# A change to a kernel

A Trainium2 kernel in raw Bass. Each change is traced through the code before it is run; then its result is given, and at the end why.

## The inputs

From the reference program:

~~~python
D_MODEL = 2048
BATCH = 1
SEQ = 256
DEPTH = 1
POOL_WINDOWS = (2, 4, 8, 16)
POOL_GROUPS = 4
POOL_WIDTH = D_MODEL // 2
POOL_GROUP_DIM = POOL_WIDTH // POOL_GROUPS
GLA_HEADS = 4
GLA_KEY_DIM = D_MODEL // 2
GLA_VALUE_DIM = D_MODEL
GLA_HEAD_K = GLA_KEY_DIM // GLA_HEADS
GLA_HEAD_V = GLA_VALUE_DIM // GLA_HEADS
GLA_GATE_RANK = 16
GLA_GATE_TAU = 16.0
GLA_CHUNK = 64
D_FF = -(-8 * D_MODEL // (3 * 256)) * 256
N_BRANCHES = 2
EPS = 1e-6
IN_SIZES = (POOL_WIDTH, GLA_KEY_DIM, GLA_KEY_DIM, GLA_VALUE_DIM, GLA_GATE_RANK, GLA_VALUE_DIM, N_BRANCHES * D_MODEL)
D_IN = sum(IN_SIZES)
DEPTH_2 = 2
MEM_TOKENS = 256
ROPE_THETA = 10000.0
Q_BLOCK = 128
MLA_HEADS = D_MODEL // 256
QK_NOPE_DIM = 128
QK_ROPE_DIM = 64
QK_HEAD_DIM = QK_NOPE_DIM + QK_ROPE_DIM
V_HEAD_DIM = 128
Q_LORA_RANK = D_MODEL // 4
KV_LORA_RANK = D_MODEL // 8
MLA_WIDTH = MLA_HEADS * V_HEAD_DIM
CONV_WIDTH = D_MODEL // 4
CONV_K = 3
MEM_HEADS = 4
MEM_HEAD_DIM = D_MODEL // 16
def setup_inputs(seed=0):
    out = dict(first_inputs(seed))
    for name, value in second_inputs(seed + 1).items():
        if name != "x":
            out[name + "_2"] = value
    return out
def setup_inputs(seed=0):
    import zlib
    import numpy as np
    out = dict(_drawn_inputs(seed))
    spreads = {}
    factors = {'b_branch_gates': 8.0,
     'q_norm_g_2': 8.0,
     'kv_norm_g_2': 8.0,
     'mem_norm_g_2': 8.0,
     'post_norm_g_2': 3.627}
    for name, (base, spread) in spreads.items():
        noise = np.random.default_rng([zlib.crc32(name.encode()), seed]).standard_normal(out[name].shape)
        drawn = base * np.exp(spread * noise) if base else spread * noise
        out[name] = __import__('jax').numpy.asarray(drawn.astype(out[name].dtype))
    for name, factor in factors.items():
        out[name] = (out[name] * factor).astype(out[name].dtype)
    return out
~~~

## The kernel

This version passes the check below. Parts that the changes do not touch are left out, as marked.

~~~python
from contextlib import ExitStack
import numpy as np
import concourse.bass as bass
from concourse import mybir
F32 = mybir.dt.float32
F32R = mybir.dt.float32r
I32 = mybir.dt.int32
ACT = mybir.ActivationFunctionType
ALU = mybir.AluOpType
AX = mybir.AxisListType
T = 256
DM = 2048
KD = DM // 128
DFF = 5632
EPS = 1e-6
NRAW, NSPLIT, AHEAD = 6, 4, 3
# ... lines 17 to 52 left out
class Queues:
# ... lines 54 to 64 left out
    def put(self, engine, stage, fn, waits, by=1):
        sem = self.sem(stage)
        need = {}
        for w in waits:
            if w is not None:
# ... lines 70 to 74 left out
        self.count[stage] += by
        fn(self.engines[engine]).then_inc(sem, by)
        return stage, self.count[stage]
    def pe(self, fn, *waits, stage="pe_bg"):
        return self.put("tensor", stage, fn, waits)
    def dve(self, fn, *waits, stage="dve_bg"):
        return self.put("vector", stage, fn, waits)
    def act(self, fn, *waits, stage="act_bg"):
        return self.put("scalar", stage, fn, waits)
    def pool(self, fn, *waits, stage="pool"):
        return self.put("gpsimd", stage, fn, waits)
    def dma(self, stage, out, in_, *waits):
        return self.put("sync", stage, lambda e: e.dma_start(out, in_), waits, by=16)
class Halves:
    def __init__(self, h, l):
        self.h, self.l, self.ready, self.read = h, l, {}, None
# ... lines 91 to 95 left out
def turns(n):
    for _ in range(n):
        yield
def build(nc, a, cst, cpool, gains, out):
    with ExitStack() as ctx:
# ... lines 101 to 114 left out
        RA, RB, RC = 68, 100, 132
        def halves(name, nk, off_h, off_l):
            return Halves(at(name + "h", [128, nk, T], off_h, F32R), at(name + "l", [128, nk, T], off_l, F32R))
        pm = [ctx.enter_context(nc.psum_tensor(f"pm{i}", [128, 2, 512], F32)) for i in range(2)]
# ... lines 119 to 122 left out
        done = {}
        def acquire(*banks):
            for b in banks:
                if b not in busy:
                    busy.add(b)
# ... lines 128 to 133 left out
        def stat(n):
            cols[0] += n
            return st[:, cols[0] - n:cols[0]]
        gens = []
        def spawn(g):
            gens.append(g)
        def pump():
            for g in list(gens):
                try:
                    next(g)
                except StopIteration:
                    gens.remove(g)
        def until(cond):
            n = 0
            while not cond():
                assert gens and n < 20000, "nothing left to wait for"
                pump()
                n += 1
        def gcol(name, i):
            o = GAINS[name][0] + i
            return gain[:, o:o + 1]
        t_c = [q.dma("d_c0", ident[:, :], cst[:, C_ID:C_ID + 128])]
# ... lines 156 to 171 stand in the diff
            yield from turns(lead)
            def evacuate(p):
                b, i, n, t = p
# ... lines 175 to 182 stand in the diff
                    if pending:
                        evacuate(pending)
                        pending = None
                    yield
                def run(e, i=i, n=n, b=b):
                    for j in range(n):
                        for half in range(2):
                            o = j * T + half * 128
                            ins = e.transpose(pb[b][:, o:o + 128], src(i + j, half), ident[:, :])
                    return ins
                t = q.pe(run, t_c[0], *bank_free[b], *toks(i), *(toks(i + 1) if n == 2 else ()), stage="pe_t")
                if pending:
                    evacuate(pending)
                pending = (b, i, n, t)
                if after is not None:
# ... lines 198 to 200 left out
        def copy_transposed(src, toks, nft, dst, put, free=(), after=None):
            yield from turns(2)
            for i in range(0, nft, 2):
                n = min(2, nft - i)
                while (b := acquire(6, 7)) is None:
# ... lines 206 to 212 left out
                t = q.pe(run, t_c[0], *bank_free[b], *toks, stage="pe_t")
                yield
                view = pb[b][:, 0:n * T].rearrange("p (n t) -> p n t", t=T)
                c = q.act(lambda e, i=i, n=n, view=view: e.activation(dst(i, n), view, ACT.Copy), t, *free)
# ... lines 217 to 220 left out
        def rstd(parts, n, toks, into):
            width = parts[1]
            s = parts[0]
            if n > 1:
                r = stat(2)
                t = q.dve(lambda e: e.tensor_reduce(r, s.rearrange("p (h c) -> p h c", h=2), AX.X, ALU.add), *toks)
                s2, toks = r, (t,)
            else:
                s2 = s
            v = stat(2)
            t = q.dve(lambda e: e.tensor_scalar(v, s2, 1.0 / width, EPS, ALU.mult, ALU.add), *toks)
            return q.pool(lambda e: e.tensor_tensor(into, v, neg_half, ALU.pow), t, t_nh)
        junk_t = [None]
        def squares(src, ssout, *toks):
# ... lines 235 to 237 left out
            junk_t[0] = q.act(lambda e: e.activation(junk[:, 0:n], src, ACT.Square, accum_out=ssout),
                              *toks, junk_t[0])
# ... lines 240 to 243 left out
        def load(j):
            g, kts = slabs[j]
            r = raw[j % NRAW][:, 0:len(kts) * g.n].rearrange("p (k n) -> p k n", n=g.n)
            free = split_done[j - NRAW] if j >= NRAW else None
            o = 0
            for ap, w in g.cols:
                loads[j] = q.dma(f"d_w{j % NRAW}", r[:, :, o:o + w],
                                 ap[kts[0] * 128:(kts[-1] + 1) * 128, :].rearrange("(k p) n -> p k n", p=128), free)
                o += w
        def emit_split(j):
# ... lines 254 to 256 left out
            free = pe_done[j - NSPLIT] if j >= NSPLIT else None
            if g.gain is None:
                th = q.act(lambda e: e.activation(h[:, 0:n], r[:, 0:n], ACT.Copy), loads[j], free, stage="act_w")
                tl = q.dve(lambda e: e.tensor_tensor(l[:, 0:n], r[:, 0:n], h[:, 0:n].bitcast(F32), ALU.subtract),
                           th, stage="dve_w")
            else:
                for i, k in enumerate(kts):
                    s = slice(i * g.n, (i + 1) * g.n)
                    th = q.act(lambda e, s=s, k=k: e.activation(h[:, s], r[:, s], ACT.Copy, scale=gcol(g.gain, k)),
                               loads[j], free, t_gain, stage="act_w")
                for i, k in enumerate(kts):
                    s = slice(i * g.n, (i + 1) * g.n)
                    tl = q.dve(lambda e, s=s, k=k: e.scalar_tensor_tensor(
                        l[:, s], r[:, s], gcol(g.gain, k), h[:, s].bitcast(F32), ALU.mult, ALU.subtract),
                        th, t_gain, stage="dve_w")
            split_done.append(tl)
            if j + NRAW < len(slabs):
                load(j + NRAW)
        def stream(groups):
            for g in groups:
                for i in range(0, len(g.kts), g.per):
# ... lines 278 to 283 stand in the diff
            pump()
            n, pair = 0, 0
            for g in groups:
                until(lambda: pm_free[pair] is not None)
                acc, free = pm[pair], pm_free[pair]
                pm_free[pair] = None
                first, last = g.kts[0], g.kts[-1]
                for i in range(0, len(g.kts), g.per):
                    kts = g.kts[i:i + g.per]
                    while len(split_done) <= min(n + AHEAD, len(slabs) - 1):
                        emit_split(len(split_done))
                    h, l = wh[n % NSPLIT], wl[n % NSPLIT]
                    for m, k in enumerate(kts):
                        until(lambda: k in g.act.ready)
                        def run(e, k=k, m=m, h=h, l=l):
                            s = slice(m * g.n, (m + 1) * g.n)
                            for half in range(2):
                                t = slice(half * 128, half * 128 + 128)
                                o = acc[:, half, 0:g.n]
                                e.matmul(o, g.act.h[:, k, t], h[:, s], start=(k == first), stop=False)
                                e.matmul(o, g.act.h[:, k, t], l[:, s], start=False, stop=False)
                                ins = e.matmul(o, g.act.l[:, k, t], h[:, s], start=False, stop=(k == last))
                            return ins
                        tok = q.pe(run, split_done[n], g.act.ready[k], *free, stage="pe_w")
                        free = ()
                        pump()
                    pe_done.append(tok)
                    n += 1
                g.act.read = tok
                for act in g.renews:
                    act.ready.clear()
                def finish(g=g, acc=acc, tok=tok, pair=pair):
# ... lines 316 to 329 stand in the diff
        hT = halves("hT", 16, RA, RA + 16)
        rs1 = stat(2)
        ss1 = stat(8)
        def start():
            toks = []
            g = transposes(lambda ft, half: X0[:, half, ft * 128:(ft + 1) * 128], lambda ft: (t_x[ft // 4],), 16, hT, 0,
                           "mix_pre", lead=0, after=lambda t: done.update(x0T=t))
            for i, _ in enumerate(g):
                if i < 8:
                    half, c = i // 4, i % 4
                    toks.append(squares(X0[:, half, c * 512:(c + 1) * 512], ss1[:, half * 4 + c:half * 4 + c + 1], t_x[c]))
                yield
            done["x0sq"] = toks[-1]
            done["rs1"] = rstd((ss1, DM), 4, toks, rs1)
        spawn(start())
# ... lines 345 to 350 left out
        paT = halves("paT", 8, RC + 32, RC + 40)
        def fin_p(c):
            def fin(acc, tok, free_now):
# ... lines 354 to 356 left out
                for half in range(2):
                    t = q.act(lambda e, half=half: e.activation(
                        p_tm[:, half, c * 512:(c + 1) * 512], acc[:, half, :], ACT.Copy, scale=rs1[:, half:half + 1]),
                        tok, done["rs1"])
                free_now(t)
                yield from turns(2)
                for i in range(2):
                    ft0 = 4 * c + 2 * i
                    while (b := acquire(4, 5)) is None:
                        yield
                    def run(e, ft0=ft0, b=b):
                        for j in range(2):
                            for h in range(2):
                                ins = e.matmul(pb[b][:, j * T:(j + 1) * T], p_tm[:, h, (ft0 + j) * 128:(ft0 + j + 1) * 128],
                                               poolM[:, h, ft0 // 2, :], start=(h == 0), stop=(h == 1))
                        return ins
                    t1 = q.pe(run, t, done["pm"], *bank_free[b])
                    yield
                    t2 = q.dve(lambda e, ft0=ft0, b=b: e.tensor_copy(
                        dT[:, ft0:ft0 + 2, :], pb[b][:, :].rearrange("p (n t) -> p n t", t=T)), t1)
                    def run2(e, ft0=ft0, b=b):
                        for j in range(2):
                            for h in range(2):
                                ins = e.matmul(pb[b][:, j * T:(j + 1) * T], wpool[:, ft0 + h, j * 128:(j + 1) * 128],
                                               dT[:, ft0 + h, :], start=(h == 0), stop=(h == 1))
                        return ins
                    yield from turns(2)
                    t3 = q.pe(run2, t2, done["wp"])
# ... lines 385 to 391 stand in the diff
            return fin
        la = at("la", [128, 2, 1024], RB + 8)
        laH = at("laH", [128, 2, 1024], RB, F32R)
        laL = at("laL", [128, 2, 1024], RB + 8, F32R)
        latmp = at("latmp", [128, 4, 512], RB + 24)
        wgu = at("wgu", [17, 1024], 214.5)
        glr = at("glr", [128, 2, 16], 219.5)
        glrT = at("glrT", [32, T], 218.5)
        def constants():
            done["pm"] = q.dma("d_pm", poolM[:, :, :, :].rearrange("p a g t -> p (a g t)"), cpool)
            yield from turns(4)
            done["wp"] = q.dma("d_wp", wpool[:, :, :], a["w_pool"][0].rearrange("g (c p) d -> p (g c) d", p=128))
            yield from turns(4)
            q.dma("d_wgu", wgu[0:16, :], a["w_gate_up"][0])
            done["wgu"] = q.dma("d_wgu", wgu[16:17, :], a["b_gate"])
            yield
            q.dma("d_cm", cM0[:, :], cst[:, C_M:C_M + 1536])
            t = q.dma("d_cm", cMask[:, :], cst[:, C_MASK:C_MASK + 448])
            yield from turns(4)
# ... lines 411 to 413 left out
        def fin_g(acc, tok, free_now):
            while "rs1" not in done:
                yield
            for half in range(2):
                t = q.act(lambda e, half=half: e.activation(glr[:, half, :], acc[:, half, 0:16], ACT.Copy,
                                                            scale=rs1[:, half:half + 1]), tok, done["rs1"])
            free_now(t)
            yield from turns(2)
            while (b := acquire(6, 7)) is None:
# ... lines 423 to 427 left out
            t = q.pe(run, t, t_c[0], *bank_free[b], stage="pe_t")
# ... lines 429 to 431 left out
            yield from turns(2)
            tl = []
            for i in range(4):
                half, c = i // 2, i % 2
                while (b := acquire(4, 5)) is None:
# ... lines 437 to 444 left out
                t3 = q.dve(lambda e, lo=lo, tm=tm, b=b: e.scalar_tensor_tensor(tm, lo, -2.0, pb[b][:, :],
                                                                               ALU.mult, ALU.add), t2)
                release(b, t3)
                yield
                t4 = q.act(lambda e, tm=tm: e.activation(tm, tm, ACT.Exp, scale=-1.0), t3)
# ... lines 450 to 456 left out
            while 7 not in paT.ready:
                yield
            yield from turns(2)
            parts = []
            for i, (lo, tm, t2, t5) in enumerate(ends):
                parts.append((lo, i // 2, slice((i % 2) * 512, (i % 2) * 512 + 512), q.dve(
                    lambda e: e.tensor_tensor(lo, lo, tm, ALU.subtract), t2, t5)))
                yield
            yield from turns(2)
            th = []
            for lo, half, cs, t6 in parts:
                th.append(q.act(lambda e: e.activation(laH[:, half, cs], lo, ACT.Copy), t6, done["pool_pe"]))
                yield
            yield from turns(2)
            for (lo, half, cs, _), t7 in zip(parts, th):
                t8 = q.dve(lambda e: e.tensor_tensor(laL[:, half, cs], lo, laH[:, half, cs].bitcast(F32), ALU.subtract), t7)
# ... lines 473 to 478 left out
        class Heads:
            read = None
            ready = {}
# ... lines 482 to 489 left out
        oT.ready = {}
# ... lines 491 to 498 left out
        def take4():
            for i in range(4):
                if ring4_free[i] is not None:
# ... lines 502 to 505 left out
        def fin_qk(h):
            def fin(acc, tok, free_now):
                while done["head"] < h - 2 or (s := take4()) is None:
# ... lines 509 to 511 left out
                for half in range(2):
                    t = q.act(lambda e, half=half: e.activation(S[:, half, :], acc[:, half, :], ACT.Copy,
                                                                scale=rs1[:, half:half + 1]), tok, done["rs1"], *f)
# ... lines 515 to 517 left out
                def put(ft, c, tr):
                    hin[h, "q" if ft < 2 else "k"] = c
                    last.append(tr)
                yield from copy_transposed(lambda ft, half: S[:, half, ft * 128:(ft + 1) * 128], (t,), 4,
                                           lambda i, n: (HQ if i == 0 else HK)[h][:, :, :], put, free=w)
                ring4_free[s[0]] = (last[-1],)
            return fin
        def fin_v(h):
            def fin(acc, tok, free_now):
                for half in range(2):
                    t = q.act(lambda e, half=half: e.activation(HV[h][:, half, :], acc[:, half, :], ACT.Copy,
                                                                scale=rs1[:, half:half + 1]), tok, done["rs1"],
# ... lines 530 to 533 left out
                spawn(head(h))
            return fin
        rsil = {}
        def fin_r(h):
            def fin(acc, tok, free_now):
                while (s := take4()) is None:
                    yield
                i, f = s
                for half in range(2):
                    t = q.act(lambda e, half=half: e.activation(ring4[i][:, half, :], acc[:, half, :], ACT.Silu,
                                                                scale=rs1[:, half:half + 1]), tok, *f)
# ... lines 545 to 551 left out
        def head(h):
# ... lines 553 to 559 left out
            def decay_exp(b, ft, half, lo, t1):
                ts = slice(half * 128, half * 128 + 128)
# ... lines 562 to 580 left out
            for l, m in enumerate((*LEVELS, 128)):
                v = E[:, :, l, :].rearrange("p f (b s m) -> p f b s m", s=2, m=m)
                for s, src, key in ((0, K, "k"), (1, Q, "q")):
                    sv = src[:, :, :].rearrange("p f (b s m) -> p f b s m", s=2, m=m)
                    for f in range(2):
                        tx = q.dve(lambda e, v=v, sv=sv, s=s, f=f: e.tensor_tensor(
                            v[:, f, :, s, :], v[:, f, :, s, :], sv[:, f, :, s, :], ALU.mult), te, hin[h, key])
                if l % 2 == 1:
                    yield
            yield from turns(2)
            while (b2 := acquire(6, 7)) is None:
                yield
            def levels(e, half, b):
                ts = slice(half * 128, half * 128 + 128)
# ... lines 595 to 599 left out
            def blocks(e):
                for half in range(2):
                    ts = slice(half * 128, half * 128 + 128)
# ... lines 603 to 611 left out
            tc = q.dve(lambda e: e.tensor_scalar(AT[:, 2, :], pb[b2][:, 256:384], 1.0 / 16.0, None, ALU.mult), tb,
                       done["at_free"])
            ta = []
            for half in range(2):
                ta.append(q.dve(lambda e: e.scalar_tensor_tensor(
                    AT[:, half, :], pb[b2][:, half * 128:half * 128 + 128], 1.0 / 16.0, ident[:, :], ALU.mult, ALU.mult),
# ... lines 618 to 620 left out
            for half in range(2):
                tm.append(q.dve(lambda e: e.tensor_tensor(TMP[:, half, :], pb[4 + half][:, 0:448], cMask[:, :], ALU.mult),
                                tl[half], done["cM"], done.get("tmp")))
                fr[4 + half] = (tm[half],)
            for l, m in enumerate(LEVELS):
                for half in range(2):
                    v = AT[:, half, :].rearrange("p (b s m) -> p b s m", s=2, m=m)[:, :, 1, :]
                    ta[half] = q.dve(lambda e: e.tensor_tensor(
                        v, v, TMP[:, half, l * 64:l * 64 + 64].rearrange("p (b m) -> p b m", m=m), ALU.add),
# ... lines 630 to 633 left out
            yield from turns(2)
            osq = stat(2)
            ors = stat(2)
# ... lines 637 to 648 left out
            for half, tok in ((0, to0), (1, to)):
                po = pb[4 + half]
                ts2 = squares(po[:, :], osq[:, half:half + 1], tok)
                v1, r1 = stat(1), ors[:, half:half + 1]
                t = q.dve(lambda e: e.tensor_scalar(v1, osq[:, half:half + 1], 1.0 / 512, EPS, ALU.mult, ALU.add), ts2)
                t = q.pool(lambda e: e.tensor_tensor(r1, v1, neg_half[:, 0:1], ALU.pow), t)
                yield
                t = q.dve(lambda e: e.scalar_tensor_tensor(
                    R[:, half, :], po[:, :], r1, R[:, half, :], ALU.mult, ALU.mult), t, rt)
# ... lines 658 to 667 left out
            oT_h.ready = {}
            lastt = []
            yield from transposes(lambda ft, half: R[:, half, ft * 128:(ft + 1) * 128], lambda ft: on, 4, oT_h, 0,
                                  "gla", 0, free=(to,), after=lastt.append)
            ring4_free[ri] = (lastt[-1],)
            for k in range(4):
                oT.ready[h * 4 + k] = oT_h.ready[k]
# ... lines 675 to 681 left out
        def load_bias(n, *w):
            if n < 8:
                c, br = n // 2, n % 2
                bi_in[n] = q.dma(f"d_bi{n % 2}", BI[n % 2][:, :],
                                 b_br[br:br + 1, c * 512:(c + 1) * 512].broadcast_to([128, 512]), *w)
        def biases():
            yield from turns(60)
# ... lines 689 to 692 left out
        def fin_gate(c, br):
# ... lines 694 to 696 left out
            def fin(acc, tok, free_now):
                bt = bi_in[n]
                while (s := take4()) is None:
# ... lines 700 to 702 left out
                for half in range(2):
                    t = q.dve(lambda e, half=half: e.scalar_tensor_tensor(
                        G[:, half, :], acc[:, half, :], rs1[:, half:half + 1], BI[i][:, :], ALU.mult, ALU.add), tok, bt, *f)
                free_now(t)
                yield from turns(2)
# ... lines 708 to 712 left out
        def fin_branch(c, br):
            def fin(acc, tok, free_now):
# ... lines 715 to 718 left out
                t = q.dve(lambda e: e.tensor_tensor(G[:, :, :], acc[:, :, :], G[:, :, :], ALU.mult), tok, tg)
# ... lines 720 to 726 left out
                t = q.dve(lambda e: e.tensor_tensor(G0[:, :, :], G0[:, :, :], G[:, :, :], ALU.add), t, done["ga", c])
                ring4_free[r] = (t,)
                lastt = []
                yield
                yield from transposes(lambda ft, half: G0[:, half, ft * 128:(ft + 1) * 128], lambda ft: (t,), 4, mixT,
                                      4 * c, free=(done["gla_end"],), after=lastt.append, lead=3)
                ring4_free[r0] = (lastt[-1],)
                done["mix", c] = lastt[-1]
            return fin
        X = at("X", [128, 2, DM], RC)
        WO = at("WO", [128, 2, DM], RC + 16)
        BC = at("BC", [128, DM], RC + 32)
        MEM = at("MEM", [128, 2, DM], RC + 40)
        memT = halves("memT", 16, RA, RA + 16)
# ... lines 741 to 746 stand in the diff
                while not bct():
                    yield
# ... lines 749 to 754 stand in the diff
                free_now(t)
                done[tag, c] = (t, w[-1])
                yield
            return fin
# ... lines 759 to 772 stand in the diff
                o = out.rearrange("b (h p) d -> p (b h) d", p=128)
                for c in range(4):
                    add(c)
                    for half in range(2):
                        done["out"] = q.dma("d_out", o[:, half, c * 512:(c + 1) * 512],
# ... lines 778 to 789 stand in the diff
                                      sq_next[:, half * 4 + c:half * 4 + c + 1], txs[c, half]))
            done["rs", tag] = rstd((sq_next, DM), 4, sq, rs_next)
            done["xT", tag] = (lastt[-1], sq[-1])
        ssw, ss2, rs2 = stat(8), stat(8), stat(2)
        def bcast(name, dst, src, *w):
            done[name] = q.dma("d_bc", dst[:, :], src.broadcast_to([128, DM]), *w)
        def reload_x(w):
            for c in range(4):
                yield from turns(3)
                t = q.dma("d_x", X[:, :, c * 512:(c + 1) * 512], x_in[:, :, c * 512:(c + 1) * 512], *w)
            done["X"] = t
        def mem_prep():
            while ("mix", 3) not in done:
                yield
            yield from turns(8)
# ... lines 805 to 808 left out
            for c in range(4):
                yield from turns(3)
                tm.append(q.dma(f"d_m{c}", MEM[:, :, c * 512:(c + 1) * 512], m_in[:, :, c * 512:(c + 1) * 512], *w))
            spawn(reload_x(w))
            yield from turns(6)
            sq = []
            i = 0
            for _ in transposes(lambda ft, half: MEM[:, half, ft * 128:(ft + 1) * 128], lambda ft: (tm[ft // 4],), 16, memT, 0,
                                free=(hT.read,), lead=2):
# ... lines 818 to 822 left out
            done["rsm"] = rstd((ssm, DM), 4, sq, rsm)
        ssm, rsm = stat(8), stat(2)
        MST = [at(f"mst{i}", [128, 2, 512], 188 + 4 * i) for i in range(2)]
        def fin_mk(l):
            def fin(acc, tok, free_now):
# ... lines 828 to 830 left out
                for half in range(2):
                    t = q.act(lambda e, half=half: e.activation(S[:, half, :], acc[:, half, :], ACT.Copy,
                                                                scale=rsm[:, half:half + 1]), tok, done["rsm"])
                free_now(t)
                def put(ft, c, tr):
# ... lines 836 to 839 left out
        def fin_mv(l):
            def fin(acc, tok, free_now):
                while "rsm" not in done:
                    yield
                for half in range(2):
                    t = q.act(lambda e, half=half: e.activation(mv[l][:, half, :], acc[:, half, :], ACT.Copy,
                                                                scale=rsm[:, half:half + 1]), tok, done["rsm"])
# ... lines 847 to 850 left out
        facc = at("facc", [128, 2, DM], RC + 16)
# ... lines 852 to 854 left out
        BC2 = at("BC2", [128, DM], RA + 24)
        ssf, ss3, rs3 = stat(8), stat(8), stat(2)
        fhold = {}
        def take2(free_list):
            for i in range(len(free_list)):
                if free_list[i] is not None:
# ... lines 861 to 865 left out
        def fin_fgate(c):
            def fin(acc, tok, free_now):
                while (s := take2(fst_free)) is None or ("rs", "wo1") not in done:
                    yield
                i, f = s
                for half in range(2):
                    t = q.act(lambda e, half=half: e.activation(FST[i][:, half, :], acc[:, half, :], ACT.Silu,
                                                                scale=rs2[:, half:half + 1]), tok, done["rs", "wo1"], *f)
# ... lines 874 to 877 left out
        def fin_fup(c, part, kt0):
            def fin(acc, tok, free_now):
# ... lines 880 to 883 left out
                for half in range(2):
                    t = q.dve(lambda e, half=half: e.scalar_tensor_tensor(
                        S[:, half, :], acc[:, half, :], rs2[:, half:half + 1], S[:, half, :], ALU.mult, ALU.mult), tok, tg)
# ... lines 887 to 889 left out
                dst = fT[part % 2]
                if kt0 == 0:
                    dst.ready.clear()
                    dst.free = dst.read
                yield from transposes(lambda ft, half: S[:, half, ft * 128:(ft + 1) * 128], lambda ft: (t,), 4, dst, kt0,
                                      free=(dst.free, memT.read, done["xT", "wo1"][1]), after=lastt.append)
                fst_free[i] = (lastt[-1],)
            return fin
        def fin_down(part, c):
            def fin(acc, tok, free_now):
                cs = slice(c * 512, (c + 1) * 512)
                if part == 0:
                    t = q.act(lambda e: e.activation(facc[:, :, cs], acc[:, :, :], ACT.Copy), tok,
                              *done["xT", "wo1"])
                else:
                    t = q.dve(lambda e: e.tensor_tensor(facc[:, :, cs], acc[:, :, :], facc[:, :, cs], ALU.add),
                              tok, done["facc", c])
                free_now(t)
                done["facc", c] = t
                if part == 2 and c == 0:
                    bcast("bc2", BC2, a["norm_ffn_post"], memT.read, done["xT", "wo1"][1])
                if part == 3:
                    w = []
# ... lines 913 to 918 stand in the diff
                    done["ffn", c] = (t, w[-1])
                yield
            return fin
        xT3 = halves("xT3", 16, RB, RB + 16)
        yT = halves("yT", 16, RA, RA + 16)
        qlT = halves("qlT", 4, RA + 8, RA + 24)
        kvT = halves("kvT", 2, RA + 6, RA + 22)
        qT = at("qT", [128, 8, T], RC + 16)
        qTr = at("qTr", [128, 4, T], RC + 24)
        kT = at("kT", [128, 8, T], RC + 28)
        vt = at("vt", [128, 2, 8, 128], RC + 36)
        gates = [at(f"gt{i}", [128, 2, 512], RC + 44 + 4 * i) for i in range(4)]
# ... lines 931 to 940 left out
        WO2 = at("WO2", [128, 2, DM], RC + 16)
        BC3 = at("BC3", [128, DM], RC + 36)
        ang = [at(f"ang{i}", [128, 2, 32], 11.5 + 0.0) for i in range(1)]
        posi = at("posi", [128, 2], 222.625, I32)
        def rope_tables():
# ... lines 946 to 949 left out
            for h in range(2):
                tp = q.dma("d_pos", posi[:, h:h + 1], a["positions_2"][0:1, h * 128:(h + 1) * 128].rearrange("a p -> p a"), *w)
            tp = q.dma("d_pos", invf[:, :], cst[:, C_INV:C_INV + 32], *w)
            yield
            pf = stat(2)
# ... lines 955 to 957 left out
            for h in range(2):
                t = q.dve(lambda e, h=h: e.tensor_scalar(an[:, h, :], invf[:, :], pf[:, h:h + 1], None, ALU.mult), t0, *w)
# ... lines 960 to 964 left out
            step(lambda e: e.tensor_scalar(n, an, 1.0 / TWO_PI, big, ALU.mult, ALU.add))
            step(lambda e: e.tensor_scalar(n, n, -big, None, ALU.add))
            step(lambda e: e.tensor_scalar(nh, n, big2, None, ALU.add))
            step(lambda e: e.tensor_scalar(nh, nh, -big2, None, ALU.add))
            step(lambda e: e.tensor_tensor(nl, n, nh, ALU.subtract))
# ... lines 970 to 972 left out
            for bits in (8, 18, 29, 48):
                c = float(np.floor(rest * 2.0 ** bits + 0.5) / 2.0 ** bits) if bits < 48 else float(np.float32(rest))
                rest -= c
                for m in (nh, nl):
                    step(lambda e, c=c, m=m, s=(an if first else r): e.scalar_tensor_tensor(
                        r, m, -c, s, ALU.mult, ALU.add))
# ... lines 979 to 984 left out
            step(lambda e: e.tensor_scalar(r, r, TWO_PI / 4, None, ALU.add))
            step(lambda e: e.tensor_scalar(mk, r, pi, None, ALU.is_gt))
            step(lambda e: e.scalar_tensor_tensor(r, mk, -TWO_PI, r, ALU.mult, ALU.add))
# ... lines 988 to 993 left out
        def rope(src, dst, heads, toks, free):
            x1, x2 = src
            d1, d2 = dst
# ... lines 997 to 1000 left out
            w = (*toks, *done["rope"], done["rope_free"])
            q.dve(lambda e: e.tensor_tensor(v[0], x1, cb, ALU.mult), *w)
            t1 = q.dve(lambda e: e.tensor_tensor(v[1], x2, sb_, ALU.mult))
            q.dve(lambda e: e.tensor_tensor(v[2], x2, cb, ALU.mult))
            t2 = q.dve(lambda e: e.tensor_tensor(v[3], x1, sb_, ALU.mult))
            q.dve(lambda e: e.tensor_tensor(d1, v[0], v[1], ALU.subtract), t1, *free)
            t = q.dve(lambda e: e.tensor_tensor(d2, v[2], v[3], ALU.add), t2)
# ... lines 1008 to 1011 left out
        def layer(l):
            src_tag = "ffn" if l == 0 else "lay0"
# ... lines 1014 to 1020 left out
            ssq, rsq, sskv, rskv = stat(2), stat(2), stat(2), stat(2)
# ... lines 1022 to 1029 left out
            def fin_ql(acc, tok, free_now):
                while not need_rs() or (s := take_s2()) is None:
# ... lines 1032 to 1034 left out
                for half in range(2):
                    t = q.act(lambda e, half=half: e.activation(S[:, half, :], acc[:, half, :], ACT.Copy,
                                                                scale=rs[:, half:half + 1]), tok, rs_tok(), *f, *prior())
                free_now(t)
                w = [squares(S[:, half, :], ssq[:, half:half + 1], t) for half in range(2)]
                ent["rsq"] = rstd((ssq, 512), 1, w, rsq)
                yield
                lt = []
                yield from transposes(lambda ft, half: S[:, half, ft * 128:(ft + 1) * 128], lambda ft: (t,), 4, qlT, 0,
                                      f"q{l}", 0, free=prior(), after=lt.append)
                s2_free[i] = (lt[-1], w[-1])
            def fin_kv(acc, tok, free_now):
                while not need_rs() or "rope" not in done or (s := take_s2()) is None:
# ... lines 1048 to 1050 left out
                for half in range(2):
                    t = q.act(lambda e, half=half: e.activation(S[:, half, 0:320], acc[:, half, 0:320], ACT.Copy,
                                                                scale=rs[:, half:half + 1]), tok, rs_tok(), *f, *prior())
                free_now(t)
                w = [squares(S[:, half, 0:256], sskv[:, half:half + 1], t) for half in range(2)]
                ent["rskv"] = rstd((sskv, 256), 1, w, rskv)
                kp = S[:, :, 256:320].rearrange("p h (o d) -> p h o d", o=1)
                kd = kpd[:, :, 0:64].rearrange("p h (o d) -> p h o d", o=1)
                tr = rope((kp[:, :, :, 0:32], kp[:, :, :, 32:64]), (kd[:, :, :, 0:32], kd[:, :, :, 32:64]), 1, (t,),
                          (done.get("kpd_free"),))
                tr = q.dve(lambda e: e.tensor_copy(kpd[:, :, 64:128], kpd[:, :, 0:64]), tr)
                yield
                lt = []
                yield from transposes(lambda ft, half: S[:, half, ft * 128:(ft + 1) * 128], lambda ft: (t,), 2, kvT, 0,
                                      f"kv{l}", 0, free=prior(), after=lt.append)
                s2_free[i] = (lt[-1], w[-1], tr)
# ... lines 1067 to 1069 left out
                yield from copy_transposed(lambda ft, half: kpd[:, half, :], (tr,), 1,
                                           lambda i, n: kpeT[:, :].rearrange("p (o t) -> p o t", o=1), put,
                                           free=(done.get("att_end"),))
            def fin_qm(acc, tok, free_now):
                while not need_rs() or (s := take_s2()) is None:
# ... lines 1075 to 1077 left out
                for half in range(2):
                    t = q.act(lambda e, half=half: e.activation(S[:, half, :], acc[:, half, :], ACT.Copy,
                                                                scale=rs[:, half:half + 1]), tok, rs_tok(), *f, *prior())
# ... lines 1081 to 1085 left out
                yield from copy_transposed(lambda ft, half: S[:, half, ft * 128:(ft + 1) * 128], (t,), 4,
                                           lambda i, n: qmT[:, i:i + n, :], put, free=prior())
                s2_free[i] = (lt[-1],)
                spawn(mem_heads())
            def fin_gt(g):
                def fin(acc, tok, free_now):
                    while not need_rs():
                        yield
                    for half in range(2):
                        t = q.act(lambda e, half=half: e.activation(gates[g][:, half, :], acc[:, half, :], ACT.Silu,
                                                                    scale=rs[:, half:half + 1]), tok, rs_tok(), *prior(),
# ... lines 1097 to 1101 left out
            def attend(lane, scores, keys, v, scale, gate_ap, gate_key, kt, extra):
# ... lines 1103 to 1105 left out
                busy.add(bank)
# ... lines 1107 to 1119 left out
                t2 = q.dve(lambda e: e.tensor_scalar(nb, mx, -scale, None, ALU.mult), t2)
                yield
                for qh in range(2):
                    t3 = q.act(lambda e, qh=qh: e.activation(P[:, qh, :], pb[bank][:, qh * T:qh * T + T], ACT.Exp,
                                                             bias=nb[:, qh:qh + 1], scale=scale,
                                                             accum_out=ls[:, qh:qh + 1]), t2, par_p[lane], *extra)
                yield from turns(2)
                t4 = q.dve(lambda e: e.reciprocal(rl, ls), t3)
                while (b := acquire(6, 7)) is None:
# ... lines 1129 to 1135 left out
                t5 = q.pe(turn, t3, *bank_free[b], stage="pe_t")
# ... lines 1137 to 1140 left out
                yield from turns(2)
# ... lines 1142 to 1152 left out
                for qh in range(2):
                    t8 = q.dve(lambda e, qh=qh: e.scalar_tensor_tensor(
                        ys[:, qh, :], pb[bank][:, qh * 128:qh * 128 + 128], rl[:, qh:qh + 1], gate_ap[:, qh, :],
                        ALU.mult, ALU.mult), t7, t4, t5, ent[gate_key])
# ... lines 1157 to 1159 left out
                yield from transposes(lambda ft, half: ys[:, half, :], lambda ft: (t8,), 1, yT, kt,
                                      free=(kvT.read if kt in (6, 7) else None,), after=lt.append)
                par_p[lane] = lt[-1]
                return t7, t8
            def mem_heads():
                while ("mkT", l) not in done or ("mv", l) not in done:
                    yield
                def one(lane):
                    for h in (lane, lane + 2):
                        hs = slice(h * 128, h * 128 + 128)
                        e7, e8 = yield from attend(
                            lane, [(lambda qh, h=h: qmT[:, h, qh * 128:qh * 128 + 128], mkT[l][:, h, :])],
                            (ent["qm", h], done["mkT", l], done["mv", l]),
                            lambda kk, hs=hs: mv[l][:, kk, hs], 128.0 ** -0.5, gates[3][:, :, hs], ("gate", 3), 12 + h,
# ... lines 1174 to 1177 left out
                spawn(one(0))
                spawn(one(1))
                return
                yield
            def fin_uq(j):
                def fin(acc, tok, free_now):
                    while "rsq" not in ent or done["ropeo_free"] is None or (s := take_s2()) is None:
# ... lines 1185 to 1188 left out
                    for half in range(2):
                        t = q.act(lambda e, half=half: e.activation(S[:, half, :], acc[:, half, 0:384], ACT.Copy,
                                                                    scale=rsq[:, half:half + 1]), tok, ent["rsq"], *f)
# ... lines 1192 to 1194 left out
                    tr = rope((sv[:, :, :, 128:160], sv[:, :, :, 160:192]), (rv[:, :, :, 0:32], rv[:, :, :, 32:64]), 2,
# ... lines 1196 to 1201 left out
                    yield from copy_transposed(lambda ft, half: S[:, half, ft * 192:ft * 192 + 128], (t,), 2,
                                               lambda i, n: qT[:, 2 * j:2 * j + 2, :], put, free=prior())
# ... lines 1204 to 1206 left out
                    yield from copy_transposed(lambda ft, half: rope_o[:, half, :], (tr,), 1,
                                               lambda i, n: qTr[:, j:j + 1, :], put2, free=prior())
                    s2_free[i] = (lt[-1], tr)
                return fin
            def fin_ukv(j):
                def fin(acc, tok, free_now):
                    while "rskv" not in ent or (s := take_s2()) is None:
# ... lines 1214 to 1218 left out
                    for half in range(2):
                        av = acc[:, half, :].rearrange("p (h d) -> p h d", h=2)
                        t = q.act(lambda e, half=half, av=av: e.activation(
                            S[:, half, 0:256].rearrange("p (h d) -> p h d", h=2), av[:, :, 0:128], ACT.Copy,
                            scale=rskv[:, half:half + 1]), tok, ent["rskv"], *f)
                        t2 = q.act(lambda e, half=half, av=av: e.activation(
                            vt[:, half, 2 * j:2 * j + 2, :], av[:, :, 128:256], ACT.Copy,
                            scale=rskv[:, half:half + 1]), *prior())
# ... lines 1227 to 1233 left out
                    yield from copy_transposed(lambda ft, half: S[:, half, ft * 128:ft * 128 + 128], (t,), 2,
                                               lambda i, n: kT[:, 2 * j:2 * j + 2, :], put,
                                               free=(ent["mem_end", 0], ent["mem_end", 1], *prior()))
                    s2_free[i] = (lt[-1],)
                    ent["heads"] = 2 * j + 2
                    if j == 0:
                        spawn(heads(0))
                        spawn(heads(1))
                return fin
            def heads(lane):
                for h in range(lane, 8, 2):
                    while ent["heads"] <= h or "kpe" not in ent:
                        yield
                    hs = slice((h % 4) * 128, (h % 4) * 128 + 128)
                    r = slice(64 * (h % 2), 64 * (h % 2) + 64)
                    e7, e8 = yield from attend(
# ... lines 1250 to 1252 left out
                        lambda kk, h=h: vt[:, kk, h, :], 192.0 ** -0.5, gates[h // 4][:, :, hs], ("gate", h // 4), h, ())
# ... lines 1254 to 1259 left out
            def fin_gc(acc, tok, free_now):
# ... lines 1261 to 1263 left out
                for half in range(2):
                    t = q.act(lambda e, half=half: e.activation(S2[i][:, half, :], acc[:, half, :], ACT.Copy,
                                                                scale=rs[:, half:half + 1]), tok, rs_tok(), *f)
# ... lines 1267 to 1364 left out
        groups.append(G(hT, w_in, o_g, 16, fin_g, per=16))
# ... lines 1366 to 1470 left out
~~~

## The check

Each version is built for the chip and then run in the instruction-level simulator with its race detector on. The run must end, and the outputs must be finite and agree with the reference within bounds. A version can fail by a data race, a semaphore race, a deadlock, NaN or inf, wrong values, a read of memory that it has not written, or a refusal by the build. The simulator fills memory that was never written with NaN and refuses most reads of bytes that still belong to an earlier tile.

## Change 1, to the kernel above

~~~diff
--- before.py
+++ after.py
@@ -156,16 +156,21 @@
         def split(ps_view, dst, kt0, n, gname, gi, toks):
             if gname is None:
                 h = q.act(lambda e: e.activation(dst.h[:, kt0:kt0 + n, :], ps_view, ACT.Copy), *toks, stage="act_h")
-                return q.dve(lambda e: e.tensor_tensor(dst.l[:, kt0:kt0 + n, :], ps_view,
-                                                       dst.h[:, kt0:kt0 + n, :].bitcast(F32), ALU.subtract),
-                             h, stage="dve_l")
+                l = q.dve(lambda e: e.tensor_tensor(dst.l[:, kt0:kt0 + n, :], ps_view,
+                                                    dst.h[:, kt0:kt0 + n, :].bitcast(F32), ALU.subtract),
+                          h, stage="dve_l")
+                for j in range(n):
+                    dst.ready[kt0 + j] = l
+                return l
+            hs = []
             for j in range(n):
-                h = q.act(lambda e, j=j: e.activation(dst.h[:, kt0 + j, :], ps_view[:, j, :], ACT.Copy,
-                                                      scale=gcol(gname, gi + j)), *toks, t_gain, stage="act_h")
+                hs.append(q.act(lambda e, j=j: e.activation(dst.h[:, kt0 + j, :], ps_view[:, j, :], ACT.Copy,
+                                                      scale=gcol(gname, gi + j)), *toks, t_gain, stage="act_h"))
             for j in range(n):
                 l = q.dve(lambda e, j=j: e.scalar_tensor_tensor(
                     dst.l[:, kt0 + j, :], ps_view[:, j, :], gcol(gname, gi + j),
-                    dst.h[:, kt0 + j, :].bitcast(F32), ALU.mult, ALU.subtract), h, t_gain, stage="dve_l")
+                    dst.h[:, kt0 + j, :].bitcast(F32), ALU.mult, ALU.subtract), hs[j], t_gain, stage="dve_l")
+                dst.ready[kt0 + j] = l
             return l
         def transposes(src, toks, nft, dst, kt0, gname=None, gi=0, free=(), after=None, lead=2):
             pending = None
@@ -175,8 +180,6 @@
                 view = pb[b][:, 0:n * T].rearrange("p (n t) -> p n t", t=T)
                 l = split(view, dst, kt0 + i, n, gname, gi + i, (t, *free))
                 release(b, l)
-                for j in range(n):
-                    dst.ready[kt0 + i + j] = l
             for i in range(0, nft, 2):
                 n = min(2, nft - i)
                 while (b := acquire(6, 7)) is None:
@@ -278,6 +281,8 @@
                     slabs.append((g, g.kts[i:i + g.per]))
             for j in range(NRAW):
                 load(j)
+                if j < 3:
+                    load_x(j + 1)
             for f in late_loads:
                 spawn(f())
             pump()
@@ -316,14 +321,19 @@
                     def free_now(*toks):
                         pm_free[pair] = toks
                     yield from g.fin(acc, tok, free_now)
-                spawn(finish())
+                f = finish()
+                if next(f, done) is not done:
+                    spawn(f)
                 pair = 1 - pair
             while gens:
                 pump()
         late_loads = []
         x_in = a["x"].rearrange("b (h p) d -> p (b h) d", p=128)
         X0 = at("x0", [128, 2, DM], RC)
-        t_x = [q.dma(f"d_xc{c}", X0[:, :, c * 512:(c + 1) * 512], x_in[:, :, c * 512:(c + 1) * 512]) for c in range(4)]
+        t_x = []
+        def load_x(c):
+            t_x.append(q.dma(f"d_xc{c}", X0[:, :, c * 512:(c + 1) * 512], x_in[:, :, c * 512:(c + 1) * 512]))
+        load_x(0)
         t_gain = q.dma("d_g", gain[:, :], gains)
         neg_half = stat(2)
         t_nh = q.pool(lambda e: e.memset(neg_half, -0.5))
@@ -385,7 +395,6 @@
                     yield
                     l = split(pb[b][:, :].rearrange("p (n t) -> p n t", t=T), paT, ft0, 2, "pool", ft0, (t3,))
                     release(b, l)
-                    paT.ready[ft0] = paT.ready[ft0 + 1] = l
                     done["pool_pe"] = t3
                     done["pool_dve"] = l
                     yield
@@ -741,6 +750,9 @@
         mkT = [at(f"mkT{l}", [128, 4, T], 200 + 8 * l) for l in range(2)]
         mv = [at(f"mv{l}", [128, 2, 512], 204 + 8 * l) for l in range(2)]
         x2T = halves("x2T", 16, RB, RB + 16)
+        def root(ssq, tok):
+            r = stat(2)
+            return r, rstd((ssq, DM), 4, [tok], r)
         def fin_out(c, WOt, BCt, bct, ssq, tag, prior=()):
             def fin(acc, tok, free_now):
                 w = []
@@ -749,6 +761,8 @@
                 for half in range(2):
                     w.append(squares(acc[:, half, :], ssq[:, half * 4 + c:half * 4 + c + 1], tok))
                 cs = slice(c * 512, (c + 1) * 512)
+                if c == 3:
+                    done["r", tag] = root(ssq, w[-1])
                 for half in range(2):
                     t = q.dve(lambda e, half=half: e.tensor_tensor(WOt[:, half, cs], acc[:, half, :], BCt[:, cs], ALU.mult),
                               *w, bct(), *[p() for p in prior])
@@ -759,14 +773,16 @@
         def residual(tag, WOt, Xt, ssq, xt, dstT, gname, sq_next, rs_next, free, out_dma=False):
             while any((tag, c) not in done for c in range(4)) or (tag == "wo1" and "X" not in done):
                 yield
-            r = stat(2)
-            tr = rstd((ssq, DM), 4, [done[tag, 3][1]], r)
+            r, tr = done["r", tag]
             txs = {}
             sq = []
-            def add(c):
-                cs = slice(c * 512, (c + 1) * 512)
-                for half in range(2):
-                    txs[c, half] = q.dve(lambda e, half=half: e.scalar_tensor_tensor(
+            def add(c, pieces=1):
+                for i in range(pieces):
+                    w = 512 // pieces
+                    add_piece(c, slice(c * 512 + i * w, c * 512 + (i + 1) * w), i)
+            def add_piece(c, cs, i):
+                for half in range(2):
+                    txs[c, half, i] = txs[c, half] = q.dve(lambda e, half=half: e.scalar_tensor_tensor(
                         Xt[:, half, cs], WOt[:, half, cs], r[:, half:half + 1], Xt[:, half, cs], ALU.mult, ALU.add),
                         tr, done[tag, c][0], xt())
             if out_dma:
@@ -778,12 +794,13 @@
                                             Xt[:, half, c * 512:(c + 1) * 512], txs[c, half])
                 return
             lastt = []
-            add(0)
+            yield from turns(4 if tag == "wo1" else 0)
+            add(0, 2)
             for c in range(4):
                 if c < 3:
                     add(c + 1)
                 yield from transposes(lambda ft, half: Xt[:, half, (4 * c + ft) * 128:(4 * c + ft + 1) * 128],
-                                      lambda ft: (txs[c, 0], txs[c, 1]), 4, dstT, 4 * c, gname, 4 * c, free=free(),
+                                      lambda ft: (txs[c, 0, 0], txs[c, 1, 0]) if ft < 2 and c == 0 else (txs[c, 0], txs[c, 1]), 4, dstT, 4 * c, gname, 4 * c, free=free(),
                                       after=lastt.append, lead=0)
                 for half in range(2):
                     sq.append(squares(Xt[:, half, c * 512:(c + 1) * 512],
@@ -913,6 +930,8 @@
                     yield
                     for half in range(2):
                         w.append(squares(facc[:, half, cs], ssf[:, half * 4 + c:half * 4 + c + 1], t))
+                    if c == 3:
+                        done["r", "ffn"] = root(ssf, w[-1])
                     for half in range(2):
                         t = q.dve(lambda e, half=half: e.tensor_tensor(facc[:, half, cs], facc[:, half, cs], BC2[:, cs],
                                                                        ALU.mult), *w, done["bc2"])
~~~

### Trace

1. Hunks in order.
- a. `split`: sets `dst.ready` itself; each gained low half waits on `hs[j]`, not the last `h`. PSUM `pb[b]`, stages `act_h`, `dve_l`.
- b. `evacuate`: the `ready` loop is removed.
- c. `stream`: `load_x(j + 1)` follows `load(j)` for j = 0, 1, 2.
- d. `finish`: first step runs at once; spawned only if it yields.
- e. `t_x` is filled by `load_x`; semaphores `d_xc0..3`, buffer `X0`.
- f. `fin_p`: the `paT.ready` line is removed.
- g, h. `root`; `fin_out` computes `done["r", tag]` at c == 3.
- i. `residual` reads `done["r", tag]`; `add` gains pieces.
- j. `turns(4)` for "wo1", `add(0, 2)`, narrower tokens for the first transposes.
- k. `fin_down` computes `done["r", "ffn"]` at c == 3.

2. Hunks a, b, f: does a PSUM bank see two engines at once? The gained path runs with n = 2 in `transposes` when `gname` is set. The first caller is `start()`, with "mix_pre" and nft = 16.
- `view = pb[b][:, 0:n * T]` is 512 fp32 columns, 2048 bytes per partition: exactly one bank, on all 128 partitions.
- ScalarE h0 reads `ps_view[:, 0, :]`, columns 0:256. ScalarE h1 reads `ps_view[:, 1, :]`, columns 256:512. Both wait on `*toks, t_gain`.
- VectorE l0 reads `ps_view[:, 0, :]`; l1 reads `ps_view[:, 1, :]`.
- Before, both l0 and l1 waited on `h` after the loop, which is h1's token. With `act_h` at count N before the pair, both waited for N+2, so ScalarE had left the bank.
- After, l0 waits on `hs[0]`, value N+1. h1 waits on no VectorE token and follows h0 directly on the ScalarE queue.
- On the first pair (i = 0, hT k = 0, 1): h0 raises `act_h` to 1, l0 may start reading columns 0:256 of bank b, and h1 is reading columns 256:512 of the same bank. Nothing printed orders l0 against h1. The same holds for i = 8 and for i = 14.
- The Trainium skill, "PSUM — Partial Sum Buffer", states that two different engines on one bank and quadrant collide, a ScalarE read with a VectorE read included, and also when the columns are disjoint. It says to guard by bank, not by address.
- `put` lines 70 to 74 are left out; the printed part loops over the tokens passed.

The wait on the last `h` was what kept the two engines apart, and it is gone. This is an unordered ScalarE/VectorE pair on one bank.

3. Data dependencies of the same hunk. l_j reads `dst.h[:, kt0 + j, :]`, written by `hs[j]`, which it waits on. `dst.ready[kt0 + j] = l` now holds l_j; a matmul on k reads `h[:, k]` and `l[:, k]`, both covered through l_j. `release(b, l)` gets l1, which waits on h1 and counts after l0 on `dve_l`. In `evacuate`, `split` receives `kt0 + i`, so the keys equal the removed ones. In `fin_p`, `split(..., paT, ft0, 2, "pool", ...)` sets ft0 and ft0 + 1. These hold, but `fin_p` carries the step 2 overlap onto banks 4 and 5, as do "gla", "q{l}" and "kv{l}".

4. Hunks c, e: is `t_x[c]` defined before use? `start()` is a generator and its body first runs in `pump()`. In `stream`, with NRAW = 6, trips j = 0, 1, 2 append `t_x[1..3]` before the printed `pump()`. The list order is 0, 1, 2, 3, so `t_x[ft // 4]` and `t_x[c]` name the right column block. Each block keeps its own semaphore `d_xc{c}`, waited at 16. The loads have no waits, so their later place on the sync queue blocks nothing. Closed by the loop standing above `pump()`.

5. Hunk d: does the eager first step change tokens? `next(f, done)` returns `done` only on exhaustion; a bare `yield` gives None and the generator is spawned. It runs after `g.act.read = tok` and the `renews` clear, as before. The first step moves from the next `pump()` to now. Before, that pump came after the first k of the next group was issued, and older generators ran first. `fin_g` and `fin_mv` guard with `while "rs1" not in done` and `while "rsm" not in done`. `fin_down` reads `done["facc", c]` from a part several groups earlier. `fin_v` and `fin_branch` read entries whose guards lie in lines left out. All instructions still carry `tok`. No printed line breaks here.

6. Hunk h: does `root` see all eight sums? At c == 3, `w[-1]` is the half-1 square into `ssq[:, 7:8]`. Each `squares` waits on `junk_t[0]`, the previous square, so the last one implies all earlier ones. The old code waited on `done[tag, 3][1]`, which is the same `w[-1]`. It also first required all four `(tag, c)` keys. Now c = 3 relies on c = 0..2 having issued their squares. Each waits in `while not bct(): yield` and `gens` is pumped in spawn order. With two `pm` pairs, group c = 3 needs `pm_free` from c = 1, and c = 2 needs it from c = 0. If `bct()` is true, c = 2 has issued its squares in its eager step or an earlier pump. If it turns true between the last pump and the eager step of c = 3, order could slip, but `bct` changes only inside generators, and c = 1 having freed its pair shows it was true before group 3 began, so c = 2 passed in a pump during group 3. Covered.

7. Hunk k. `root(ssf, w[-1])` follows a `yield` at part 3; each c has the same path in the printed lines, so c = 3 squares last. Lines 913 to 915 above that `yield` are not printed. `done["ffn", 3]` is set after `done["r", "ffn"]`, so `residual` finds the key. The same order holds in `fin_out`, where `done[tag, c]` comes last. `stat(2)` is taken once per tag as before, so `st` does not grow.

8. Hunks i, j. `add(0, 2)` has w = 256: piece 0 covers columns 0:256, piece 1 covers 256:512. For c = 0, `transposes` at i = 0 calls `toks(0)` and `toks(1)`, reading columns 0:256, and gets `txs[0, 0, 0]`, `txs[0, 1, 0]`, the piece-0 writers. At i = 2 it reads 256:512 and gets `txs[0, half]`, overwritten by piece 1. The squares for c = 0 read 0:512 and wait on `txs[0, half]`; that count on `dve_bg` lies above piece 0's, so both pieces are included. For c = 1..3 and the `out_dma` path pieces = 1, unchanged. `r[:, half:half + 1]` is read behind `tr`. Operands and engines are those of the old instruction on narrower slices.

9. Weighing. Steps 3 to 8 close on printed lines, with some guards in step 5 unseen. Step 2 stays open: l0 on VectorE and h1 on ScalarE read one PSUM bank with no order between them. The missing order is present on every schedule and is met at the first evacuation of `hT`, before any other changed code matters. The values would be right if the detector let two reads of disjoint columns pass, which is the remaining route to a pass. The forecast is a PSUM bank conflict reported as a data race.

Verdict before the run: it fails with a data race (chance of passing: 27 in 100).

### Result

The version failed with a data race.

~~~text
PsumBankConflict: PSUM bank conflict (core 0): DVE READ(pb6) and the earlier Activation READ(pb6) both use PSUM bank 6, partitions 0-31, and nothing orders them: the earlier instruction is Activation instruction #3 and engine DVE is only synchronized with Activation instructions through #2.
Prior Instruction I-210 : ACT Activation out=[dt.float32r@hTh_75_set+256:[[4096, 128], [1, 256]]] in=[dt.float32@pb6_set+256:[[512, 128], [1, 256]], 0, dt.float32@gain_50_set+1:[[144, 128], [1, 1]], 0] func=ActivationFunctionType.Copy  update:S[act_h]++1
Current Instruction I-213 : DVE TensorScalarPtr wait:S[d_g]>=16 out=[dt.float32r@hTl_76_set:[[4096, 128], [1, 256]]] in=[dt.float32@pb6_set:[[512, 128], [1, 256]], dt.float32@gain_50_set:[[144, 128], [1, 1]], dt.float32@hTh_75_set:[[4096, 128], [1, 256]]] op0=AluOpType.mult reverse0=False op1=AluOpType.subtract reverse1=False apply_transpose=False is_tensor_scalar_addr=False is_scalar_tensor_tensor=True is_tensor_tensor_scan=False negate_second_output=False  update:S[dve_l]++1
~~~

## Trying a fix

Step 2 found it. The message's Prior I-210 is h1 on `pb6` columns 256:512, Activation #3; its Current I-213 is l0 on columns 0:256, synchronized only through #2. `hs[j]` set it off; a wait on `hs[-1]` in the shared `split` also mends every other gained caller.

~~~diff
--- before.py
+++ after.py
@@ -170,5 +170,5 @@
                 l = q.dve(lambda e, j=j: e.scalar_tensor_tensor(
                     dst.l[:, kt0 + j, :], ps_view[:, j, :], gcol(gname, gi + j),
-                    dst.h[:, kt0 + j, :].bitcast(F32), ALU.mult, ALU.subtract), hs[j], t_gain, stage="dve_l")
+                    dst.h[:, kt0 + j, :].bitcast(F32), ALU.mult, ALU.subtract), hs[-1], t_gain, stage="dve_l")
                 dst.ready[kt0 + j] = l
             return l
~~~

With `hs[-1]` the first low half waits for the last `act_h` count of its pair, so ScalarE has left the bank before VectorE reads it. `dst.ready` still carries one token per column block. No semaphore count or space total changes, and the wait points at earlier work, so no cycle arises. The remaining risk is a second fault that the early stop hid, most likely in the eager `finish` step, whose guards are partly left out. Chance of passing: 84 in 100.

The patched version passed the check.

The run confirms that waiting on `hs[-1]` removes the fault, in the simulator; the patched version was not run on a chip. The patch cures it and gives up one overlap: the first low half no longer runs beside the second ScalarE copy. `dst.ready` per column block stays. The eager `finish` step and the early `root` passed with the rest, but no run tested either alone.

## Why change 1 failed

The Trainium skill, "PSUM — Partial Sum Buffer", gives the rule: two engines may not use one bank and quadrant at once, even as two readers of disjoint columns. Before the change, both low halves waited on `h`, the token of the last copy, and that wait kept the engines apart.

A chip would be harmed where the two reads overlap: the skill reports a `PSUM_COLLISION` error, status 1004, and mostly wrong data for colliding readers (not run).

The trace in hindsight. Step 2 decided it: engines, columns and the first `hT` pair match the message.

Step 3 is false where it puts "gla", "q{l}" and "kv{l}" on banks 4 and 5: they go through `transposes`, which calls `acquire(6, 7)`.

Step 5 is false in "that pump came after the first k of the next group was issued": `until(lambda: pm_free[pair] is not None)` and `until(lambda: k in g.act.ready)` can pump earlier. It is also false in "All instructions still carry `tok`": the VectorE multiply in `fin_out` waits on `*w, bct()` and `prior`, and `t2` in `fin_ukv` on `*prior()` alone. Its left-out guard for `fin_v` does not exist for `done["rs1"]`, which the first instruction of `fin` reads with no loop above it.

Step 7 is false in "Lines 913 to 915 above that `yield` are not printed": the hunk opens with that `yield`, directly below the printed `w = []`.

Steps 5, 6 and 7 rested in part on left-out lines: step 6 on what `bct` tests, and steps 6 and 7 on the order of the groups. Step 9 is therefore false in "Steps 3 to 8 close on printed lines", since it excepts only guards in step 5. The patched version keeps that code and passed, which settles them for the simulator only. Step 9's doubt is settled: the detector refuses unordered reads by two engines of disjoint columns in one bank and quadrant.

To carry over. When a wait is narrowed from the last producer to a per-slice producer, check whether two engines can then be in the same PSUM bank and quadrant at once. Reads of disjoint columns count as a collision.
